# A change to a kernel

A Trainium2 kernel in Tile. Each change is traced through the code before it is run; then its result is given, and at the end why.

## The inputs

From the reference program:

~~~python
D_MODEL = 1024
BATCH = 1
SEQ = 512
DEPTH = 1
DEC_BATCH = 1
DEC_SEQ = 64
PAST_LEN = 1024
CHUNK = 64
EPS = 1e-6
D_FF = 4096
SSD_HEADS = 16
SSD_HEAD_DIM = 64
SSD_WIDTH = SSD_HEADS * SSD_HEAD_DIM
SSD_GROUPS = 4
SSD_STATE = 128
SSD_CONV = 4
SSD_CONV_DIM = SSD_WIDTH + 2 * SSD_GROUPS * SSD_STATE
ATT_HEADS = 8
ATT_HEAD_DIM = 64
ATT_WIDTH = ATT_HEADS * ATT_HEAD_DIM
ATT_LEFT_CHUNKS = 8
ATT_PAST = ATT_LEFT_CHUNKS * CHUNK
REL_CLIP = 128
MLSTM_HEADS = 4
MLSTM_HEAD_DIM = 128
MLSTM_WIDTH = MLSTM_HEADS * MLSTM_HEAD_DIM
IN_SIZES = (SSD_WIDTH, SSD_CONV_DIM, SSD_HEADS,
            ATT_WIDTH, ATT_WIDTH, ATT_WIDTH,
            MLSTM_WIDTH, MLSTM_WIDTH, MLSTM_WIDTH, MLSTM_WIDTH, MLSTM_HEADS, MLSTM_HEADS,
            3 * D_MODEL)
IN_DIM = sum(IN_SIZES)
kernel_name = "hybrid_streaming_ssd_band_mlstm_step"
~~~

The reference program's inputs, by name, type and shape:

~~~text
x_prompt: float32 [1, 512, 1024]
x_sample: float32 [1, 64, 1024]
cache_attn_k: float32 [1, 1, 512, 8, 64]
cache_attn_v: float32 [1, 1, 512, 8, 64]
state_ssd: float32 [1, 1, 16, 64, 128]
state_ssd_conv: float32 [1, 1, 3, 2048]
state_mlstm_c: float32 [1, 1, 4, 128, 128]
state_mlstm_n: float32 [1, 1, 4, 128]
state_mlstm_m: float32 [1, 1, 4]
norm_ffn1: float32 [1, 1024]
w_ffn1_in: float32 [1, 1024, 8192]
w_ffn1_out: float32 [1, 4096, 1024]
norm_mix: float32 [1, 1024]
w_in: float32 [1, 1024, 9752]
ssd_conv_w: float32 [1, 4, 2048]
ssd_conv_b: float32 [1, 2048]
ssd_dt_bias: float32 [1, 16]
ssd_a_log: float32 [1, 16]
ssd_d: float32 [1, 16]
ssd_norm: float32 [1, 1024]
attn_rel_bias: float32 [1, 257, 8]
mlstm_gate_bias: float32 [1, 8]
mlstm_norm: float32 [1, 512]
w_proj_ssd: float32 [1, 1024, 1024]
w_proj_attn: float32 [1, 512, 1024]
w_proj_mlstm: float32 [1, 512, 1024]
w_out: float32 [1, 1024, 1024]
norm_ffn2: float32 [1, 1024]
w_ffn2_in: float32 [1, 1024, 8192]
w_ffn2_out: float32 [1, 4096, 1024]
final_norm: float32 [1024]
~~~

## The kernel

This version passes the check below. Parts that the changes do not touch are left out, as marked.

~~~python
from collections import deque
from contextlib import ExitStack, contextmanager, nullcontext
from functools import partial
import numpy as np
import concourse.bass as bass
import concourse.tile as tile
from concourse import mybir
from concourse.masks import make_identity
F32 = mybir.dt.float32
F32R = mybir.dt.float32r
AF = mybir.ActivationFunctionType
ALU = mybir.AluOpType
AX = mybir.AxisListType
T = 576
TP = 512
HALVES = ((0, 256), (256, 320))
CH = [(0, 128), (128, 128), (256, 128), (384, 128), (512, 64)]
NB = 63
NS = 115
FH = 288
NPLAIN = 4
BUFS = {"g": 9, "t": 5, "P": 4, "Q": 2, "bias": 2}
FBUFS = {"P": 5, "g": 5, "s": 3}
WBUFS = {"wr": 5, "wx": 4, "wy": 2, "ph": 6, "pl": 6}
PBUFS = {"s": 2, "x": 2, "v": 1}
NWARM = 14
AHEAD = 5
EVAC = 300
NGATES = {10: 0, 11: 4}
STAY = (8, 9, 10, 11)
ORDER = [(c[0], int(c[1])) for c in "a0 a1 m0 s0 a2 a3 s1 m1 s2 m2 s3 m3".split()]
TC = {"schedule_with_timeline_sim": True}
C_G1, C_GM, C_GS, C_G2, C_GF = 0, 8, 16, 24, 32
C_D = 40
C_CW = 48
C_CB = 112
C_ML = 128
C_GB = 132
C_AL = 183
C_M0 = 134
C_CS = 135
C_N = 203
O_Z, O_X, O_B, O_C, O_DT = 0, 1024, 2048, 2560, 3072
O_AQ, O_AK, O_AV = 3088, 3600, 4112
O_MQ, O_MK, O_MV, O_MO, O_MI, O_MF = 4624, 5136, 5648, 6160, 6672, 6676
O_GS, O_GA, O_GM = 6680, 7704, 8728
class Rows(list):
    def __getitem__(self, at):
        p, k, t = at
        return super().__getitem__(k)[p, t]
class Hybrid:
    def __init__(self, ctx, tc, I, O):
        self.tc, self.nc, self.I, self.O = tc, tc.nc, I, O
        self.op = None
        self.stay = {}
        self.plan = []
        self.splan = []
        self.ahead = {}
        self.pin = {}
        self.b_i = 0
        self.behind = 0
        self.jobs, self.gap, self.side = deque(), 0, iter(())
        nc = self.nc
        self.const = ctx.enter_context(tc.tile_pool(name="const", bufs=1))
        self.dram = ctx.enter_context(tc.tile_pool(name="scr", bufs=1, space=bass.MemoryType.DRAM))
        c = self.const
        self.R1 = c.tile([128, 8, T], F32, name="R1")
        self.rs = c.tile([128, T], F32, name="rs")
        self.small = ctx.enter_context(tc.tile_pool(name="small", bufs=8, reuse_waits="tile"))
        self.wt = ctx.enter_context(tc.tile_pool(name="wt", bufs=1, reuse_waits="tile"))
        self.xs = self.dram.tile([128, 8, T], F32, name="xs")
        self.ys = [self.dram.tile([128, T], F32, name=f"ys{i}") for i in range(16)]
        self.gs = [self.dram.tile([128, T], F32, name=f"gs{i}") for i in range(24)]
        self.scr = self.dram.tile([24, T], F32, name="scr_rows")
    @contextmanager
    def pools(self, name, **which):
        with ExitStack() as s:
            for n, kw in which.items():
                kw = kw or {}
                setattr(self, n, s.enter_context(self.tc.tile_pool(name=name + n, bufs=1, reuse_waits="tile", **kw)))
            yield
    PS = dict(space=bass.MemoryType.PSUM)
    def operand_tiles(self, pool):
        TG, ops = {}, {}
        for group in ((self.T_X1,), (self.T_X4,), (self.T_X3, self.T_A11), (self.T_A22,), (self.T_A21, self.T_X2)):
            n = len(group)
            hl = [pool.tile([128, n, 4, FH], F32R, name=f"T{p}{n}{group[0]}") for p in "HL"]
            TG[group[0]] = hl
            for i, t in enumerate(group):
                ops[t] = [v[:, i, :, :] for v in hl]
        return TG, ops
    def pair_of(self, pool, shape, names):
        return [pool.tile(shape, F32R, name=n) for n in names]
    @contextmanager
    def ffn_phase(self, name):
        with self.wide(name), self.pools(name, tp=None, wp=None):
            self.mixer = False
            self.TG, self.T = self.operand_tiles(self.tp)
            self.hidden = ExitStack()
            self.hidden_tiles(name)
            yield
            self.hidden.close()
    @contextmanager
    def wide(self, name):
        with self.pools(name, acc=self.PS, psp=self.PS):
            self.pbufs = {"x": 2}
            self.banks, self.bank_i = 6, 0
            yield
    def hidden_tiles(self, name):
        self.hidden.close()
        self.hidden.enter_context(self.pools(name, yp=dict(side="right"), qp=dict(side="right")))
        self.sqp = self.qp, {"na": 1, "sq": 2}
        self.YH, self.YL = self.pair_of(self.yp, [128, 8, T], ("YH", "YL"))
    def t(self, tag, shape=(128, T)):
        pool = self.gp if tag == "g" else self.fp
        return pool.tile(list(shape), F32, name=tag, tag=tag, bufs=BUFS[tag])
    def P(self, shape=(128, T)):
        pool, bufs = (self.fp, BUFS["P"]) if self.mixer else (self.wp, FBUFS["P"])
        return pool.tile(list(shape), F32, name="P", tag="P", bufs=bufs)
    def Q(self, shape=(128, 5, 128)):
        return self.fp.tile(list(shape), F32, name="Q", tag="Q", bufs=BUFS["Q"])
    def unit(self, shape, tag, bufs):
        return self.fp.tile(list(shape), F32, name=tag, tag=tag, bufs=bufs)
    def b(self, step, r0):
        i = 2 + self.b_i % 2 * 3
        self.b_i += 1
        self.nc.scalar.dma_start(self.R1[:, i:i + 2, :], self.rows(r0, 128, step))
        return [self.R1[:, i + j, :] for j in range(3)]
    def bank(self):
        i = self.bank_i % self.banks
        self.bank_i += 1
        return self.acc.tile([128, 512], F32, name="acc", tag=f"acc{i}", bufs=1)
    def half_bank(self, i):
        return self.acc.tile([128, 512], F32, name="acc", tag=f"acc{i}", bufs=1)[:, :FH]
    def ps(self, tag):
        return self.psp.tile([128, 512], F32, name="ps_" + tag, tag=tag, bufs=self.pbufs[tag])
    def squares(self, tag):
        pool, bufs = self.sqp
        if pool is self.op:
            return self.op.tile([128, T], F32, name=bufs[tag], tag=bufs[tag], bufs=2)[:, :320]
        return pool.tile([128, 320], F32, name=tag, tag=tag, bufs=bufs[tag])
    def sm(self):
        return self.small.tile([128, 8], F32, name="sm", tag="sm")
    def setup(self):
        nc, c = self.nc, self.const
        self.cst = c.tile([128, C_N], F32, name="cst")
        self.ones = c.tile([128, 128], F32, name="ones")
        nc.gpsimd.memset(self.ones, 1.0)
        self.mhalf = c.tile([128, 1], F32, name="mhalf")
        nc.gpsimd.memset(self.mhalf, -0.5)
        nc.gpsimd.tensor_tensor(self.sm()[:, 0:2], self.ones[:, 0:2], self.mhalf.broadcast_to([128, 2]), op=ALU.pow)
        warm = self.ps("x")
        for _ in range(NWARM):
            nc.tensor.matmul(warm[:, :128], self.ones, self.ones, start=True, stop=True)
        self.ident = c.tile([128, 128], F32, name="ident")
        make_identity(nc, self.ident)
        self.mask = c.tile([128, 128], F32, name="mask")
        nc.gpsimd.affine_select(out=self.mask, in_=self.ones, compare_op=ALU.is_ge, fill=0.0,
                                base=0, pattern=[[1, 128]], channel_multiplier=-1)
        self.zero = c.tile([128, 3], F32, name="zero")
        nc.gpsimd.memset(self.zero, 0.0)
    def weights(self, desc):
        if desc in self.ahead:
            return self.ahead.pop(desc)
        i = len(self.plan)
        self.plan.append(desc)
        return [self.weight_half(i, c) for c in (0, 512)]
    def weight_half(self, i, c):
        w = self.ring("wr")
        self.wload = self.nc.sync.dma_start(w, self.I["wblk"][i][:, c:c + 512]).ins
        return self.parts(w)
    def ring(self, tag, dt=F32, shape=(128, 512)):
        pool = self.gp if tag == "wy" else self.wt
        return pool.tile(list(shape), dt, name=tag, tag=tag, bufs=WBUFS[tag])
    def parts(self, src):
        return self.split(src, self.ring("ph", F32R), self.ring("pl", F32R))
    def col(self, name, n0):
        return (name, 0, 1024, n0, 128), [(0, 128, 8)]
    def matmuls(self, ps, h, parts, c0, step, nk, xh, xl, k0, ks=None):
        nc = self.nc
        a, n = HALVES[h]
        for k in ks or range(nk):
            o = k * step + c0
            hi, lo = parts[o // 512]
            wsl = slice(o % 512, o % 512 + 128)
            for i, (wt, xx) in enumerate(((hi, xh), (hi, xl), (lo, xh))):
                nc.tensor.matmul(ps[:, :n], wt[:, wsl], xx[:, k0 + k, a:a + n],
                                 start=(k == 0 and i == 0), stop=(k == nk - 1 and i == 2))
    def gemm(self, tiles, xh, xl, k0=0, half_major=False, order=(0, 1), beside=0):
        if half_major:
            wt = {}
            for h in order:
                if h == order[0] and beside:
                    a, n = HALVES[h]
                    made = []
                    for desc, outs in tiles[:beside]:
                        wt[desc] = self.weights(desc)
                        made.append((wt[desc], self.bank(), outs[0][1]))
                    for k in range(8):
                        for parts, ps, _ in made:
                            self.matmuls(ps, h, parts, 0, 128, 8, xh, xl, k0, (k,))
                    for _, ps, evac in made:
                        evac(h, ps[:, :n], slice(a, a + n))
                for desc, outs in tiles[beside if h == order[0] else 0:]:
                    if desc not in wt:
                        wt[desc] = self.weights(desc)
                    for c0, evac in outs:
                        a, n = HALVES[h]
                        ps = self.bank()
                        with (self.tc.issue_after(self.pin.pop(desc)) if desc in self.pin else nullcontext()):
                            self.matmuls(ps, h, wt[desc], c0, desc[4], desc[2] // 128, xh, xl, k0)
                        evac(h, ps[:, :n], slice(a, a + n))
            return
        for desc, outs in tiles:
            wt = self.weights(desc)
            for c0, evac in outs:
                for h in range(2):
                    a, n = HALVES[h]
                    ps = self.bank()
                    self.matmuls(ps, h, wt, c0, desc[4], desc[2] // 128, xh, xl, k0)
                    evac(h, ps[:, :n], slice(a, a + n))
    def split(self, src, hi, lo):
        self.cast = self.nc.scalar.copy(hi, src).ins
        self.nc.vector.tensor_tensor(lo, src, hi.bitcast(F32), op=ALU.subtract)
        return hi, lo
    def sumsq(self, x, k, h, acc, first=None):
        nc = self.nc
        a, n = HALVES[h]
        if first is True or first is None and k == 0:
            nc.scalar.activation(acc[:, :n], x[:, k, a:a + n], AF.Square)
            return
        sq = self.squares("sq")
        nc.scalar.activation(sq[:, :n], x[:, k, a:a + n], AF.Square)
        nc.vector.tensor_tensor(acc[:, :n], acc[:, :n], sq[:, :n], op=ALU.add)
    def rsqrt(self, r, src, m, scale, eps=1e-6):
        nc = self.nc
        first = nc.vector.tensor_scalar(r[:, :m], src, scale, eps, op0=ALU.mult, op1=ALU.add)
        second = nc.gpsimd.tensor_tensor(r[:, :m], r[:, :m], self.mhalf.broadcast_to([128, m]), op=ALU.pow)
        return first.ins, second.ins
    def total(self, sqs, n, pt):
        for c in range((n + 127) // 128):
            L = min(128, n - c * 128)
            for i, sq in enumerate(sqs):
                last = self.nc.tensor.matmul(pt[:L, c:c + 1], sq[:, c * 128:c * 128 + L], self.ones[:, 0:1],
                                             start=(i == 0), stop=(i == len(sqs) - 1))
        return last.ins
    def spread(self, pt, n):
        nc = self.nc
        r = self.sm()
        m = n // 128
        first = self.rsqrt(r, pt[:, :m], m, 1.0 / 1024)
        if n % 128:
            nc.vector.tensor_scalar(r[:64, m:m + 1], pt[:64, m:m + 1], 1.0 / 1024, 1e-6, op0=ALU.mult, op1=ALU.add)
            nc.gpsimd.tensor_tensor(r[:64, m:m + 1], r[:64, m:m + 1], self.mhalf[:64], op=ALU.pow)
        ps = self.ps("x")
        for c in range((n + 127) // 128):
            L = min(128, n - c * 128)
            nc.tensor.matmul(ps[:, c * 128:c * 128 + L], r[:L, c:c + 1].broadcast_to([L, 128]), self.ident[:L, :L],
                             start=True, stop=True)
        return ps, first
    def scaled(self, x, g0, hi, lo, k, sl, tile=False):
        nc = self.nc
        g = self.cst[:, g0 + k:g0 + k + 1]
        x = x if tile else x[:, k, sl]
        first = nc.scalar.activation(hi[:, k, sl], x, AF.Copy, scale=g)
        nc.vector.scalar_tensor_tensor(lo[:, k, sl], x, g, hi[:, k, sl].bitcast(F32),
                                       op0=ALU.mult, op1=ALU.subtract)
        return first.ins
    def norm(self, x, g0, hi, lo):
        nc = self.nc
        with self.tc.high_priority(offset=1500):
            for h, (a, n) in enumerate(HALVES):
                sl = slice(a, a + n)
                acc = self.squares("na")
                for k in range(8):
                    self.scaled(x, g0, hi, lo, k, sl)
                    self.sumsq(x, k, h, acc)
                pt = self.ps("x")
                self.total([acc], n, pt)
                nc.scalar.copy(self.rs[:, sl], self.spread(pt, n)[0][:, :n])
    def norm_first(self, x, g0, hi, lo, pin):
        nc, tc = self.nc, self.tc
        after = []
        for h, (a, n) in enumerate(HALVES):
            sl = slice(a, a + n)
            sq = self.s0.tile([128, 8, n], F32, name="sq0", tag=f"sq{h}")
            pt = self.ps("x")
            with ExitStack() as order:
                for i in after:
                    order.enter_context(tc.issue_after(i))
                with (nullcontext() if h else tc.issue_after(self.cast_first[0])):
                    for k in range(8):
                        scaled = self.scaled(x, g0, hi, lo, k, sl)
                if h == 0:
                    order.enter_context(tc.issue_after(scaled))
                    order.enter_context(tc.issue_after(self.cast_first[1]))
                for k in range(8):
                    nc.scalar.activation(sq[:, k, :], x[:, k, sl], AF.Square)
                    if k:
                        nc.vector.tensor_tensor(sq[:, 0, :], sq[:, 0, :], sq[:, k, :], op=ALU.add)
                with tc.high_priority(offset=1500):
                    last = self.total([sq[:, 0, :]], n, pt)
                    if h == 0:
                        self.pin[pin] = last
                    ps, after = self.spread(pt, n)
                    nc.scalar.copy(self.rs[:, sl], ps[:, :n])
    def norm_out(self, x, g0, out):
        nc = self.nc
        with self.tc.high_priority(offset=1500):
            for h in (1, 0):
                a, n = HALVES[h]
                sl = slice(a, a + n)
                acc = self.squares("na")
                pt = self.ps("x")
                for k in range(8):
                    if h == 0 and k == 7:
                        sq = self.squares("sq")
                        nc.scalar.activation(sq[:, :n], x[:, k, sl], AF.Square)
                        self.total([acc, sq], n, pt)
                    else:
                        self.sumsq(x, k, h, acc)
                    nc.scalar.activation(x[:, k, sl], x[:, k, sl], AF.Copy, scale=self.cst[:, g0 + k:g0 + k + 1])
                if h:
                    self.total([acc], n, pt)
                    ps, _ = self.spread(pt, n)
                    rb = self.rs[:, :320]
                    nc.scalar.copy(rb, ps[:, :n])
                else:
                    r = self.sm()
                    self.rsqrt(r, pt[:, :2], 2, 1.0 / 1024)
        tr = [self.bank() for _ in range(4)]
        for k in range(8):
            for c in range(2):
                nc.tensor.transpose(tr[2 * c + k // 4][:, (k % 4) * 128:(k % 4 + 1) * 128],
                                    x[:, k, c * 128:(c + 1) * 128], self.ident)
        for i in range(4):
            o = self.ring("wr")
            if i % 2:
                nc.vector.tensor_scalar(o, tr[i], r[:, i // 2:i // 2 + 1], None, op0=ALU.mult)
            else:
                nc.scalar.activation(o, tr[i], AF.Copy, scale=r[:, i // 2:i // 2 + 1])
            eng = nc.sync if i % 2 else nc.scalar
            eng.dma_start(out[0][i // 2 * 128:(i // 2 + 1) * 128, i % 2 * 512:(i % 2 + 1) * 512], o)
        a, n = HALVES[1]
        sl = slice(a, a + n)
        for k in range(8):
            eng = nc.gpsimd if k % 2 else nc.vector
            eng.tensor_tensor(x[:, k, sl], x[:, k, sl], rb, op=ALU.mult)
            if k % 4 == 3:
                nc.sync.dma_start(out[1].rearrange("(k p) t -> p k t", p=128)[:, k - 3:k + 1, :], x[:, k - 3:k + 1, sl])
    def operands(self, x, g0, kk):
        nc = self.nc
        put = lambda src, t: self.split(src, *(v[:, :, kk, :] for v in self.TG[t]))
        buf = lambda tag: self.op.tile([128, 2, FH], F32, name=tag, tag=tag, bufs=2)
        b1, b2 = buf("xk"), buf("xk")
        for xk, k in ((b1, kk), (b2, kk + 4)):
            nc.vector.scalar_tensor_tensor(xk.rearrange("p h t -> p (h t)"), x[:, k, :],
                                           self.cst[:, g0 + k:g0 + k + 1], self.rs, op0=ALU.mult, op1=ALU.mult)
        put(b1[:, 0:1, :], self.T_X4)
        put(b2[:, 1:2, :], self.T_X1)
        d1 = buf("xd")
        nc.vector.tensor_tensor(d1, b1, b2[:, 1:2, :].broadcast_to([128, 2, FH]), op=ALU.subtract)
        put(d1, self.T_X3)
        d2 = buf("xd")
        nc.vector.tensor_tensor(d2[:, 0, :], b1[:, 1, :], b1[:, 0, :], op=ALU.subtract)
        nc.vector.tensor_tensor(d2[:, 1, :], b2[:, 0, :], b1[:, 0, :], op=ALU.subtract)
        put(d2, self.T_A21)
        d3 = buf("xd")[:, 0:1, :]
        nc.vector.tensor_tensor(d3, b2[:, 1:2, :], b2[:, 0:1, :], op=ALU.subtract)
        put(d3, self.T_A22)
    T_X3, T_A11, T_A21, T_X2, T_A22, T_X4, T_X1 = range(7)
    def fetch_sums(self, desc):
        nc = self.nc
        i = len(self.splan)
# ... lines 375 to 384 left out
        def add():
            with self.tc.issue_after(self.sums_after):
                nc.gpsimd.dma_start(x12, src[:, 1:3, :], accum_op=ALU.add)
        return {"x12": x12, "src": src}, add
    def fetch(self, raw):
        for q in (2, 3, 0) if self.mixer else (0, 2, 3):
            raw[q] = self.ring("wr")
            self.nc.sync.dma_start(raw[q], raw["src"][:, q, :])
    def operand(self, raw, t):
        x12 = raw["x12"]
        add = lambda o, one, two: self.nc.gpsimd.tensor_tensor(o, one, two, op=ALU.add)
# ... lines 396 to 405 left out
        return self.parts({self.T_X1: x12[:, 0, :], self.T_X2: x12[:, 1, :], self.T_X3: x3, self.T_X4: x4,
                           self.T_A11: raw[0], self.T_A22: raw[2], self.T_A21: raw[3]}[t])
    def stream(self, seq, order, banks):
        uses = [(n - d, t) for n in range(len(seq) + 1) for d, t in order if 0 <= n - d < len(seq)]
        raw, ops, st, begin = {}, {}, {}, {}
        def make(n, t):
            for m in range(n, min(n + 3, len(seq))):
                if m not in raw:
                    raw[m], begin[m] = self.fetch_sums(seq[m][0])
                if m in begin and (m < n + 2 or t == self.T_X3):
                    begin.pop(m)()
                if m < n + 2 and 0 not in raw[m]:
                    self.fetch(raw[m])
            ops[n, t] = self.operand(raw[n], t)
# ... lines 420 to 433 left out
    def pairs(self, seq):
        nc = self.nc
        order = ((0, self.T_X1), (0, self.T_A11), (1, self.T_A22), (0, self.T_X4), (0, self.T_X3), (1, self.T_X2),
                 (0, self.T_A21))
        H = (slice(0, FH), slice(FH, T))
        def tmp(ps, scale):
            o = self.gp.tile([128, FH], F32, name="uv", tag="uv", bufs=4)
            with self.tc.high_priority(offset=EVAC):
                nc.scalar.activation(o, ps, AF.Copy, scale=scale)
            return o
        def emit(ps, scale, other=None, op=None):
            def go(dst, a=0, b=FH, func=None):
                with self.tc.high_priority(offset=EVAC):
                    if other is None:
                        nc.scalar.activation(dst, ps[:, a:b], func or AF.Copy, scale=scale)
                        return
                    nc.vector.scalar_tensor_tensor(dst, ps[:, a:b], scale, other[:, a:b], op0=ALU.mult, op1=op)
                if func:
                    nc.scalar.activation(dst, dst, func)
            return go
# ... lines 454 to 475 left out
    def tick(self):
        next(self.side, None)
        if self.gap:
            self.gap -= 1
        while not self.gap and self.jobs:
            gap = next(self.jobs[0], None)
            if gap is None:
                self.jobs.popleft()
            else:
                self.gap = gap
    def drain(self):
        for _ in self.side:
            pass
        for job in self.jobs:
            for _ in job:
                pass
        self.jobs.clear()
    def plain(self, tiles, half_major=False):
        def evac(scale, put):
            def go(h, ps, sl):
                def emit(dst, a=0, b=None, func=None):
                    b = ps.shape[1] if b is None else b
                    self.nc.vector.scalar_tensor_tensor(dst, ps[:, a:b], scale, self.rs[:, sl.start + a:sl.start + b],
                                                        op0=ALU.mult, op1=ALU.mult)
                    if func:
                        self.nc.scalar.activation(dst, dst, func)
                put(h, sl, emit)
            return go
        self.gemm([((name, 0, 1024, c, 128), [(0, evac(scale, put))]) for (name, c), scale, put in tiles],
                  self.XH, self.XL, half_major=half_major)
    def product(self, ps, ops, moving, start):
        self.tick()
        hi, lo = ops
        th, tl = moving
        for kk in range(4):
            wsl = slice(kk * 128, (kk + 1) * 128)
            for i, (wt, xx) in enumerate(((hi, th), (hi, tl), (lo, th))):
                self.nc.tensor.matmul(ps, wt[:, wsl], xx[:, kk, :], start=(start and kk == 0 and i == 0),
                                      stop=(kk == 3 and i == 2), skip_group_check=True)
    def swiglu(self, done):
        nc = self.nc
        s = {}
        def on(t, ps):
            if t == self.T_X1:
                s["g"] = self.wp.tile([128, 2, FH], F32, name="g", tag="g", bufs=FBUFS["g"])
# ... lines 521 to 539 left out
    def residual(self, x, m, done):
        parts = {self.T_X1: (0, 1, 0.5), self.T_A11: (0, 1, 0.5), self.T_X3: (1, 1, -0.5), self.T_X4: (1, 0, 0.5),
                 self.T_A22: (1, 0, -0.5), self.T_A21: (1, 1, 0.5), self.T_X2: (0, 0, 0.5)}
        def on(t, ps):
            e, h, scale = parts[t]
            o = x[:, 2 * m + e, h * FH:(h + 1) * FH]
            self.nc.vector.scalar_tensor_tensor(o, ps, scale, o, op0=ALU.mult, op1=ALU.add)
            if t == self.T_X2 and done:
                done()
        return on
# ... lines 550 to 567 left out
    def hidden_parts(self, slot, g):
        self.split(g.rearrange("p h t -> p (h t)"), self.YH[:, slot, :], self.YL[:, slot, :])
        yield 1
    def ffn(self, x, g0, win, wout, name, last=(0, 1)):
        nc = self.nc
        rs = self.rs
        def evac_a(box):
            def go(h, ps, sl):
                s = self.op.tile([128, 320], F32, name="s", tag="s", bufs=FBUFS["s"])
                n = ps.shape[1]
                nc.vector.tensor_tensor(s[:, :n], ps, rs[:, sl], op=ALU.mult)
                nc.scalar.activation(s[:, :n], s[:, :n], AF.Silu)
                turn = nc.gpsimd.tensor_tensor(s[:, :n], s[:, :n], rs[:, sl], op=ALU.mult)
                if box is boxes[1]:
                    self.sums_after = turn.ins
                box[h] = s
            return go
        def evac_b(box):
            def go(h, ps, sl):
                n = ps.shape[1]
                if h == 0:
                    box["g"] = self.wp.tile([128, 2, FH], F32, name="g", tag="g", bufs=FBUFS["g"])
                g = box["g"].rearrange("p h t -> p (h t)")
                nc.vector.tensor_tensor(g[:, sl], ps, box[h][:, :n], op=ALU.mult)
            return go
        def evac_o(ot):
            def go(h, ps, sl):
                nc.vector.scalar_tensor_tensor(x[:, ot, sl], ps, 0.5, x[:, ot, sl], op0=ALU.mult, op1=ALU.add)
            return go
        def at(c, j):
            return (8 * c + (j if c == 3 else j % 2 * 4 + j // 2)) * 128
        boxes = [{} for _ in range(NPLAIN)]
        tiles = []
        for j, box in enumerate(boxes):
            tiles.append(((win, 0, 1024, at(0, j), 128), [(0, evac_a(box))]))
            tiles.append(((win, 0, 1024, 4096 + at(0, j), 128), [(0, evac_b(box))]))
        with self.pools(name, op=None):
            self.gemm(tiles[:3], self.YH, self.YL, half_major=True, beside=2 if name == "a" else 0)
            for k in range(4):
                self.operands(x, g0, k)
                self.gemm(tiles[3 + k:4 + k], self.YH, self.YL)
                if k == 1:
                    self.loads_after = self.wload
            self.gemm(tiles[7:], self.YH, self.YL)
        def second_tiles():
            self.hidden.close()
            self.hidden.enter_context(self.pools(name, yp=dict(side="right")))
            _, self.T2 = self.operand_tiles(self.yp)
        second_tiles()
        got, free = {}, [True]
        def flush():
            if not free[0]:
                return
            for c, j in sorted(got):
                if c == 3:
                    self.jobs.append(self.hidden_parts(j, got.pop((c, j))))
                elif j % 2 == 0 and (c, j + 1) in got:
                    self.jobs.append(self.hidden_operands(j // 2, got.pop((c, j)), got.pop((c, j + 1))))
                    if j == 6:
                        free[0] = False
        def unit(c, j):
            def done(g):
                got[c, j] = g
                flush()
            return (win, 0, 4096 + at(c, j), at(c, j)), self.T, self.swiglu(done)
        def out(c, m):
            def done():
                free[0] = True
                if c == 2:
                    self.hidden_tiles(name)
                flush()
            return (wout, 1024 * c, 256 * m, 256 * m + 128), self.T2, self.residual(x, m, done if m == 3 else None)
# ... lines 640 to 643 left out
        for c in range(1, 4):
            seq += [unit(c, j) for j in range(2)] + [out(c - 1, m) for m in range(4)] + [unit(c, j) for j in range(2, 8)]
        order = ((0, self.T_X1), (1, self.T_A22), (0, self.T_A11), (1, self.T_A21), (0, self.T_X3), (1, self.T_X2),
                 (0, self.T_X4))
        self.stream(seq, order, lambda n: {self.T_X1: n % 3, self.T_A11: 3, self.T_X4: 4 + n % 2})
# ... lines 649 to 655 left out
    def gates(self, pre):
# ... lines 657 to 660 left out
        ps = self.ps("x")
# ... lines 662 to 666 left out
        S = X[:, :, 0:20]
# ... lines 668 to 689 left out
        ps = self.ps("x")
# ... lines 691 to 697 left out
        ps, ps2 = self.ps("x"), self.ps("s")
# ... lines 699 to 706 left out
        ms = self.small.tile([128, 8], F32, name="ms", tag="ms", bufs=1)
# ... lines 708 to 723 left out
        mo = self.small.tile([128, 2], F32, name="mo", tag="mo", bufs=1)
# ... lines 725 to 730 left out
        ps = self.ps("x")
# ... lines 732 to 735 left out
    def rows(self, r0, n, step=0):
        return bass.AP(self.scr.tensor, self.scr.offset + r0 * T, [[0, n]] + [[step * T, 2]] * bool(step) + [[1, T]])
    def attn_gemm(self, i):
        nc = self.nc
        out, count = {}, {}
        def put(then):
            def go(h, sl, emit):
                if then not in out:
                    out[then] = self.t("g")
                emit(out[then][:, sl])
                count[then] = count.get(then, 0) + 1
                if count[then] == 2 and then != "q":
                    nc.sync.dma_start(self.O[then][i * 128:(i + 1) * 128, :], out[then])
            return go
        tiles = [(("w_in", O_AQ + i * 128), 0.125, put("q")),
                 (("w_in", O_AK + i * 128), 1.0, put("k")), (("w_in", O_AV + i * 128), 1.0, put("v"))]
        return tiles, out
    def tok_major(self, src, dst, c0=0, s0=512):
        nc = self.nc
        ps = self.ps("x")
        for c in range(4):
            nc.tensor.transpose(ps[:, c * 128:(c + 1) * 128], src[:, c * 128:(c + 1) * 128], self.ident)
        with self.tc.high_priority(offset=EVAC):
            nc.scalar.copy(dst[:, 0:4, c0:c0 + 128], ps.rearrange("p (c f) -> p c f", f=128))
        ps2 = self.ps("x")
        nc.tensor.transpose(ps2[0:64, 0:128], src[:, s0:s0 + 64], self.ident)
        with self.tc.high_priority(offset=EVAC):
            nc.vector.tensor_copy(dst[0:64, 4, c0:c0 + 128], ps2[0:64, 0:128])
    def attn(self, i, t):
        nc = self.nc
        q, kT, vT = t["q"], t["k"], t["v"]
        H = (slice(0, 64), slice(64, 128))
# ... lines 768 to 783 left out
        y = self.t("t")
        def scaled(P, nk, total):
            r = self.sm()
            nc.vector.reciprocal(r[:, 0:1], total)
            nc.scalar.activation(P[:, :nk], P[:, :nk], AF.Copy, scale=r[:, 0:1])
        def turned(P, nk):
            PT = self.Q()
            for k0 in range(0, nk, 512):
                pt = self.ps("x")
                n = min(512, nk - k0)
                L = min(n, 128)
# ... lines 795 to 836 left out
        for c in range(4):
            PT = [turned(P, 128 * (c + 1)) for P in Ps]
# ... lines 839 to 847 left out
        PT = turned(Ps[0], 576)
# ... lines 849 to 860 left out
        def put(key, func=None):
            def go(hf, sl, emit):
                if key not in out:
                    out[key] = self.t("g")
                emit(out[key][:, sl], func=func)
            return go
        tiles = [(("w_in", off + h * 128), sc, put(d, f))
                 for off, d, sc, f in ((O_MK, "k", 128 ** -0.5, None), (O_MV, "v", 1.0, None), (O_MQ, "q", 1.0, None),
                                       (O_MO, "o", 0.5, AF.Tanh))]
        return tiles, out
    def ml(self, h, t):
        nc = self.nc
        q, k, v, o = t["q"], t["k"], t["v"], t["o"]
        nmB, eiB, _ = self.b(4, 16 + h)
# ... lines 875 to 884 left out
        D = self.P()
# ... lines 886 to 907 left out
        C = None
        for c, (a, n) in enumerate(CH):
            if c == 4:
                C = C0
# ... lines 912 to 926 left out
            C = C2
# ... lines 928 to 990 left out
        def zed(j, col):
            return ("w_in", col), 1.0, lambda h, sl, emit: emit(self.R1[:, j, sl])
        tiles = [conv("B", 8 + g, O_B + g * 128), conv("C", 12 + g, O_C + g * 128),
                 conv("x0", 2 * g, O_X + g * 256), conv("x1", 2 * g + 1, O_X + g * 256 + 128),
                 zed(0, O_Z + g * 256), zed(1, O_Z + g * 256 + 128)]
        return tiles, out
    def ssd(self, g, t):
# ... lines 998 to 1005 left out
        last = nc.scalar.activation(self.R1[:, 0, :], self.R1[:, 0, :], AF.Silu)
# ... lines 1007 to 1013 left out
        ps = self.ps("s")
# ... lines 1015 to 1019 left out
        ps = self.ps("s")
# ... lines 1021 to 1023 left out
        self.tok_major(Bf, bt, s0=515)
        yield 1
        st = lambda: self.unit([128, 128], "st", 7)
        for j in range(2):
# ... lines 1028 to 1091 left out
            D = self.cst[:, C_D + 2 * g + j:C_D + 2 * g + j + 1]
# ... lines 1093 to 1109 left out
            R = self.R1[:, j, :]
# ... lines 1111 to 1125 left out
    def ssd_norm(self):
        self.nc.sync.dma_start(self.O["co"], self.co)
        yield 2
        for (a, n), acc in zip(HALVES, self.ss):
            pt = self.ps("x")
            self.total([acc], n, pt)
            yield 1
            self.nc.scalar.copy(self.rs[:, a:a + n], self.spread(pt, n)[0][:, :n])
            yield 1
    def merge_gates(self, i):
        nc = self.nc
        def put(n):
            box = []
            def go(h, sl, emit):
                if not box:
                    box.append(self.t("g"))
                emit(box[0][:, sl], func=AF.Tanh)
                box.append(h)
                if n in STAY:
                    self.stay[n] = box[0]
                elif len(box) == 3:
                    nc.sync.dma_start(self.gs[n], box[0])
            return go
        return [(("w_in", O_GS + n * 128), 0.5, put(n)) for n in (2 * i, 2 * i + 1)]
    def merge(self):
        nc, tc = self.nc, self.tc
        def rows():
            return [Rows(self.mp.tile([128, T], F32R, name=f"Y{v}", tag=f"{v}{i}", bufs=1) for i in range(8)) for v in "HL"]
        ys = [self.mp.tile([128, T], F32, name="y", tag="y", bufs=4) for _ in range(4)]
        YH, YL = rows()
        merged = self.mp.tile([128, 8, T], F32, name="merged")
        ZH, ZL = [Rows(self.xp.tile([128, T], F32R, name=f"Z{v}{i}") for i in range(8)) for v in "HL"]
        def load(src):
            y = ys.pop() if ys else self.mp.tile([128, T], F32, name="y", tag="y", bufs=4)
            nc.gpsimd.dma_start(y, src)
            return y
        gates = deque((8 * b + n) for b in (1, 2, 0) for n in range(8))
        loaded = deque()
        def fill(n):
            while gates and len(loaded) < n:
                i = gates.popleft()
                if i in STAY:
                    y = self.stay[i]
                else:
                    y = self.t("g")
                    self.last = nc.gpsimd.dma_start(y, self.gs[i]).ins
                loaded.append((i, y))
        def put(n, branch):
            box = {}
            def go(h, ps, sl):
                if not box:
                    i, box["t"] = loaded.popleft()
                    assert i == 8 * branch + n
                    fill(5)
                t = box["t"][:, sl]
                o = merged[:, n, sl] if branch == 1 else t
                nc.vector.scalar_tensor_tensor(o, t, 1.0, ps, op0=ALU.add, op1=ALU.mult)
                if branch != 1:
                    nc.gpsimd.tensor_tensor(merged[:, n, sl], merged[:, n, sl], t, op=ALU.add)
            return go
        def heads(*which):
            for i in which:
                y = self.early[i] if i < 4 else load(self.ys[i])
                if i < 4:
                    self.split(y, YH[:, i, :], YL[:, i, :])
                else:
                    self.scaled(y, C_ML - 4, YH, YL, i, slice(0, T), tile=True)
        def half(branch, which):
            w = ("w_proj_attn", "w_proj_mlstm")[branch - 1]
            for m in which:
                self.gemm([((w, 0, 512, m * 256, 256), [(e * 128, put(2 * m + e, branch)) for e in range(2)])],
                          YH, YL, k0=4 * branch - 4)
        def ssd(which):
            for k in which:
                y = load(self.ys[8 + k])
                nc.vector.scalar_tensor_tensor(y, y, self.cst[:, C_GS + k:C_GS + k + 1], self.rs,
                                               op0=ALU.mult, op1=ALU.mult)
                self.split(y, ZH[:, k, :], ZL[:, k, :])
        with tc.high_priority(offset=1500):
# ... lines 1205 to 1215 left out
        tiles = [(("w_proj_ssd", 0, 1024, n * 128, 128), [(0, put(n, 0))]) for n in range(8)]
        self.gemm(tiles[:4], ZH, ZL)
        with tc.issue_after(self.last):
            for k in range(0, 8, 2):
                nc.gpsimd.dma_start(self.R1[:, k:k + 2, :], self.xs[:, k:k + 2, :])
        self.gemm(tiles[4:5], ZH, ZL)
        self.gemm(tiles[5:], ZH, ZL, half_major=True)
        XH, XL = rows()
        for a, n in HALVES:
# ... lines 1225 to 1227 left out
        def res(n):
            def go(h, ps, sl):
                nc.vector.scalar_tensor_tensor(self.R1[:, n, sl], ps, 0.5, self.R1[:, n, sl], op0=ALU.mult, op1=ALU.add)
            return go
        tiles = [(("w_out", 0, 1024, n * 128, 128), [(0, res(n))]) for n in range(8)]
        self.gemm(tiles[:3], XH, XL, half_major=True)
        self.gemm(tiles[3:5], XH, XL)
        self.gemm(tiles[5:], XH, XL, half_major=True)
    def run(self):
        nc, tc = self.nc, self.tc
        x = self.R1
        with self.ffn_phase("a"):
            xin = self.I["xT"].rearrange("(k p) t -> p k t", p=128)
            with self.pools("a0", s0=None):
                self.setup()
                first = [("w_ffn1_in", 0, 1024, c, 128) for c in (0, 4096, 512)]
                self.plan += first[:2]
                parts = {}
                nc.sync.dma_start(self.cst, self.I["cst"])
                parts[0, 0] = self.weight_half(0, 0)
                self.cast_first = [self.cast]
                for k in range(0, 8, 2):
                    eng = nc.sync if k == 2 else nc.scalar
                    eng.dma_start(x[:, k:k + 2, 0:256], xin[:, k:k + 2, 0:256])
                for i, c in ((1, 0), (0, 512), (1, 512)):
                    parts[i, c] = self.weight_half(i, c)
                self.cast_first.append(self.cast)
                nc.scalar.activation(self.sm(), self.ones[:, 0:8], AF.Silu)
                for i in range(2):
                    self.ahead[first[i]] = [parts[i, c] for c in (0, 512)]
                self.ahead[first[2]] = self.weights(first[2])
                for k in range(0, 8, 4):
                    nc.sync.dma_start(x[:, k:k + 4, 256:576], xin[:, k:k + 4, 256:576])
                self.norm_first(x, C_G1, self.YH, self.YL, first[2])
            self.ffn(x, C_G1, "w_ffn1_in", "w_ffn1_out", "a")
            for a, n in HALVES:
                for k in range(0, 8, 2):
                    nc.sync.dma_start(self.xs[:, k:k + 2, a:a + n], x[:, k:k + 2, a:a + n])
        self.mixer = True
        with self.pools("m", gp=dict(side="right")):
            with self.pools("m", tp=None):
                self.TG, self.T = self.operand_tiles(self.tp)
                self.co = self.gp.tile([128, 16, 6], F32, name="co")
                self.TM = self.gp.tile([128, 5, 128], F32, name="TM")
                nc.gpsimd.memset(self.TM, 1.0)
                self.branches(x)
            with self.wide("mm"), self.pools("mm", mp=None, xp=None):
                self.merge()
        self.behind = WBUFS["wx"]
        with self.ffn_phase("c"):
            self.norm(x, C_G2, self.YH, self.YL)
            self.ffn(x, C_G2, "w_ffn2_in", "w_ffn2_out", "c", last=(1, 0))
            self.norm_out(x, C_GF, (self.O["y0"], self.O["y1"]))
        assert (len(self.plan), len(self.splan)) == (NB, NS), (len(self.plan), len(self.splan))
    def branches(self, x):
        nc = self.nc
        units = {"a": (self.attn_gemm, self.attn), "m": (self.ml_gemm, self.ml), "s": (self.ssd_gemm, self.ssd)}
        got = {u: units[u[0]][0](u[1]) for u in ORDER[:2]}
        with self.wide("m0"), self.pools("m0", xp=None, op=None):
            self.sqp = self.op, {"na": "xd", "sq": "xk"}
            self.XH, self.XL = self.pair_of(self.xp, [128, 8, T], ("XH", "XL"))
            self.norm(x, C_GM, self.XH, self.XL)
            tiles = [t for u in ORDER[:2] for t in got[u][0]]
            self.plain(tiles[:3], half_major=True)
            for n, t in enumerate(tiles[3:]):
                self.operands(x, C_GM, n)
# ... lines 1294 to 1296 left out
            def put_gate(h, sl, emit):
                emit(pre[:, sl])
                nc.vector.tensor_scalar(pre[:, sl], pre[:, sl], self.cst[:, C_GB:C_GB + 1], None, op0=ALU.add)
            self.plain([(("gate", 0), 1.0, put_gate)])
        with self.pools("m", acc=self.PS, psp=self.PS, fp=None):
            self.pbufs = PBUFS
            self.sqp = self.fp, {"sq": 2}
            na = self.fp.tile([128, T], F32, name="sumsq")
            self.ss = [na[:, a:a + n] for a, n in HALVES]
            def queue(n):
                self.jobs.append(units[ORDER[n][0]][1](ORDER[n][1], got[ORDER[n]][1]))
                if n == len(ORDER) - 1:
                    self.jobs.append(self.ssd_norm())
# ... lines 1310 to 1326 left out
_INS = {"xT": (1024, T), "wblk": (NB, 128, 1024), "sblk": (NS, 128, 2048), "cst": (128, C_N), "bias": (128, 8, 256), "ckT": (512, 512),
        "cv": (512, 512), "s0": (128, 1024), "mc0": (4, 128, 129)}
_OUTS = {"y0": (256, 1024), "y1": (1024, T - 256), "k": (512, T), "v": (512, T), "s": (2, 128, 1024), "co": (128, 16, 6),
         "c": (2, 4, 128, 129), "m": (4, 2)}
def build(tc, I, O):
    with ExitStack() as ctx:
        k = Hybrid(ctx, tc, I, O)
        k.run()
    return k.plan, k.splan
def pack(plans, inp):
    plan, splan = plans
# ... lines 1338 to 1349 left out
    for i, (n, r0, nr, c0, ncol) in enumerate(plan):
# ... lines 1351 to 1358 left out
    cst = np.zeros((128, C_N), f32)
# ... lines 1360 to 1381 left out
def unpack(r):
    y1, k, v = (np.ascontiguousarray(r[n].T) for n in ("y1", "k", "v"))
    y = np.concatenate([r["y0"], y1], axis=0)
    res = [y[:TP].reshape(1, TP, 1024), y[TP:].reshape(1, 64, 1024)]
    for i, sl in enumerate((slice(0, TP), slice(TP, T))):
        n = sl.stop - sl.start
        res += [k[sl].reshape(1, 1, n, 8, 64), v[sl].reshape(1, 1, n, 8, 64),
                r["s"][i].T.reshape(1, 1, 16, 64, 128),
                r["co"][:, :, 3 * i:3 * i + 3].transpose(2, 1, 0).reshape(1, 1, 3, 2048),
                r["c"][i, :, :, :128].reshape(1, 1, 4, 128, 128), r["c"][i, :, :, 128].reshape(1, 1, 4, 128),
                r["m"][:, i].reshape(1, 1, 4)]
    return tuple(np.ascontiguousarray(x) for x in res)
def kernel(**inputs):
    import concourse.bacc as bacc
    from concourse.bass_utils import run_bass_kernel_spmd
    nc = bacc.Bacc("TRN2", target_bir_lowering=False, num_devices=1, dynamic_dma_scratch_size=8192)
    I = {k: nc.dram_tensor("in_" + k, s, F32, kind="ExternalInput").ap() for k, s in _INS.items()}
    O = {k: nc.dram_tensor("out_" + k, s, F32, kind="ExternalOutput").ap() for k, s in _OUTS.items()}
    with tile.TileContext(nc, **TC) as tc:
        plan = build(tc, I, O)
    arrays = {"in_" + k: v for k, v in pack(plan, inputs).items()}
    r = run_bass_kernel_spmd(nc, [arrays], core_ids=[0]).results[0]
    return unpack({k: r["out_" + k] for k in _OUTS})
~~~

## The check

Each version is built for the chip and then run in the instruction-level simulator with its race detector on. The run must end, and the outputs must be finite and agree with the reference within bounds. A version can fail by a data race, a semaphore race, a deadlock, NaN or inf, wrong values, a read of memory that it has not written, or a refusal by the build. The simulator fills memory that was never written with NaN and refuses most reads of bytes that still belong to an earlier tile. Tile gives a tile its slot at its first write; tiles of one tag take their slots in the order in which the code first writes them, while other ready work may be reordered; a deadlock over slots is found when the kernel is built.

## Change 1, to the kernel above

~~~diff
--- before.py
+++ after.py
@@ -56,7 +56,7 @@
         self.plan = []
         self.splan = []
         self.ahead = {}
-        self.pin = {}
+        self.between = None
         self.b_i = 0
         self.behind = 0
         self.jobs, self.gap, self.side = deque(), 0, iter(())
@@ -184,31 +184,35 @@
             hi, lo = parts[o // 512]
             wsl = slice(o % 512, o % 512 + 128)
             for i, (wt, xx) in enumerate(((hi, xh), (hi, xl), (lo, xh))):
-                nc.tensor.matmul(ps[:, :n], wt[:, wsl], xx[:, k0 + k, a:a + n],
-                                 start=(k == 0 and i == 0), stop=(k == nk - 1 and i == 2))
-    def gemm(self, tiles, xh, xl, k0=0, half_major=False, order=(0, 1), beside=0):
+                last = nc.tensor.matmul(ps[:, :n], wt[:, wsl], xx[:, k0 + k, a:a + n],
+                                        start=(k == 0 and i == 0), stop=(k == nk - 1 and i == 2))
+        return last.ins
+    def gemm(self, tiles, xh, xl, k0=0, half_major=False, order=(0, 1), between=None):
         if half_major:
             wt = {}
             for h in order:
-                if h == order[0] and beside:
+                if h == order[0] and between:
                     a, n = HALVES[h]
                     made = []
-                    for desc, outs in tiles[:beside]:
+                    for desc, outs in tiles:
                         wt[desc] = self.weights(desc)
                         made.append((wt[desc], self.bank(), outs[0][1]))
-                    for k in range(8):
-                        for parts, ps, _ in made:
-                            self.matmuls(ps, h, parts, 0, 128, 8, xh, xl, k0, (k,))
+                    for group in (made[:2], made[2:]):
+                        for k in range(8):
+                            for parts, ps, _ in group:
+                                last = self.matmuls(ps, h, parts, 0, 128, 8, xh, xl, k0, (k,))
+                    with self.tc.issue_after(last):
+                        between()
                     for _, ps, evac in made:
                         evac(h, ps[:, :n], slice(a, a + n))
-                for desc, outs in tiles[beside if h == order[0] else 0:]:
+                    continue
+                for desc, outs in tiles:
                     if desc not in wt:
                         wt[desc] = self.weights(desc)
                     for c0, evac in outs:
                         a, n = HALVES[h]
                         ps = self.bank()
-                        with (self.tc.issue_after(self.pin.pop(desc)) if desc in self.pin else nullcontext()):
-                            self.matmuls(ps, h, wt[desc], c0, desc[4], desc[2] // 128, xh, xl, k0)
+                        self.matmuls(ps, h, wt[desc], c0, desc[4], desc[2] // 128, xh, xl, k0)
                         evac(h, ps[:, :n], slice(a, a + n))
             return
         for desc, outs in tiles:
@@ -278,32 +282,31 @@
                 pt = self.ps("x")
                 self.total([acc], n, pt)
                 nc.scalar.copy(self.rs[:, sl], self.spread(pt, n)[0][:, :n])
-    def norm_first(self, x, g0, hi, lo, pin):
+    def norm_first(self, x, g0, hi, lo):
         nc, tc = self.nc, self.tc
         after = []
         for h, (a, n) in enumerate(HALVES):
             sl = slice(a, a + n)
-            sq = self.s0.tile([128, 8, n], F32, name="sq0", tag=f"sq{h}")
+            acc = self.s0.tile([128, 320], F32, name="na0", tag="na0", bufs=2)[:, :n]
             pt = self.ps("x")
             with ExitStack() as order:
-                for i in after:
+                for i in after if h else self.cast_first[:1]:
                     order.enter_context(tc.issue_after(i))
-                with (nullcontext() if h else tc.issue_after(self.cast_first[0])):
-                    for k in range(8):
-                        scaled = self.scaled(x, g0, hi, lo, k, sl)
-                if h == 0:
-                    order.enter_context(tc.issue_after(scaled))
-                    order.enter_context(tc.issue_after(self.cast_first[1]))
                 for k in range(8):
-                    nc.scalar.activation(sq[:, k, :], x[:, k, sl], AF.Square)
+                    scaled = self.scaled(x, g0, hi, lo, k, sl)
+                for i in () if h else (scaled, self.cast_first[1]):
+                    order.enter_context(tc.issue_after(i))
+                for k in range(8):
+                    sq = self.s0.tile([128, 320], F32, name="sq0", tag="sq0", bufs=3)[:, :n] if k else acc
+                    nc.scalar.activation(sq, x[:, k, sl], AF.Square)
                     if k:
-                        nc.vector.tensor_tensor(sq[:, 0, :], sq[:, 0, :], sq[:, k, :], op=ALU.add)
-                with tc.high_priority(offset=1500):
-                    last = self.total([sq[:, 0, :]], n, pt)
-                    if h == 0:
-                        self.pin[pin] = last
-                    ps, after = self.spread(pt, n)
-                    nc.scalar.copy(self.rs[:, sl], ps[:, :n])
+                        nc.vector.tensor_tensor(acc, acc, sq, op=ALU.add)
+            if h == 0:
+                yield
+            with tc.high_priority(offset=1500):
+                self.total([acc], n, pt)
+                ps, after = self.spread(pt, n)
+                nc.scalar.copy(self.rs[:, sl], ps[:, :n])
     def norm_out(self, x, g0, out):
         nc = self.nc
         with self.tc.high_priority(offset=1500):
@@ -602,7 +605,8 @@
             tiles.append(((win, 0, 1024, at(0, j), 128), [(0, evac_a(box))]))
             tiles.append(((win, 0, 1024, 4096 + at(0, j), 128), [(0, evac_b(box))]))
         with self.pools(name, op=None):
-            self.gemm(tiles[:3], self.YH, self.YL, half_major=True, beside=2 if name == "a" else 0)
+            self.gemm(tiles[:3], self.YH, self.YL, half_major=True, between=self.between)
+            self.between = None
             for k in range(4):
                 self.operands(x, g0, k)
                 self.gemm(tiles[3 + k:4 + k], self.YH, self.YL)
@@ -1258,8 +1262,10 @@
                 self.ahead[first[2]] = self.weights(first[2])
                 for k in range(0, 8, 4):
                     nc.sync.dma_start(x[:, k:k + 4, 256:576], xin[:, k:k + 4, 256:576])
-                self.norm_first(x, C_G1, self.YH, self.YL, first[2])
-            self.ffn(x, C_G1, "w_ffn1_in", "w_ffn1_out", "a")
+                steps = self.norm_first(x, C_G1, self.YH, self.YL)
+                next(steps)
+                self.between = lambda: next(steps, None)
+                self.ffn(x, C_G1, "w_ffn1_in", "w_ffn1_out", "a")
             for a, n in HALVES:
                 for k in range(0, 8, 2):
                     nc.sync.dma_start(self.xs[:, k:k + 2, a:a + n], x[:, k:k + 2, a:a + n])
~~~

### Trace

1. Hunks in order.
- `__init__`: `self.pin` becomes `self.between = None`.
- `matmuls`: returns the last matmul's instruction.
- `gemm`: `beside` becomes `between`. The first half takes all tiles, emits groups `made[:2]` and `made[2:]`, calls `between()` under `issue_after(last)`, then evacuates and continues.
- `norm_first`: becomes a generator. `sq0` of [128,8,n] per half is replaced by tag `na0` (2 slots of 320) and tag `sq0` (3 slots of 320) in pool `s0`. It yields once, in half 0.
- `ffn`: passes `self.between`, then clears it.
- `run`: the generator is started, and `self.ffn(...)` moves inside `with self.pools("a0", s0=None)`.

2. Does the generator run fully, and in a legal order? `next(steps)` runs half 0 through the squares, leaves the `ExitStack`, and stops at `yield`. `between()` resumes with `total`, `spread` and the copy to `rs[:, 0:256]`, then runs all of half 1, which has no yield, so the generator ends. `next(steps, None)` absorbs the end. No `issue_after` context stays open across the yield, because the `with ExitStack()` block ends before it.

3. Are `rs` and the operands written before they are read? `between()` stands before the `evac(h, ps[:, :n], ...)` loop, so `rs[:, 0:256]` is written first. Half 1's `scaled` calls write YH and YL columns 256:576 before the h=1 pass of `gemm` traces its reads. For h=0 the matmuls read only columns 0:256, written before the yield. The order closes.

4. Control flow: is the h=0 pass done twice, or h=1 skipped? `continue` sits in the `if h == order[0] and between:` body, so h=0 skips the ordinary loop. For h=1 the condition is false, and all three tiles run with the `wt` already made. In the second FFN `self.between` is None, so the ordinary loop runs both halves. No printed use of `pin` remains.

5. PSUM: `wide` gives six `acc` tags and two `x` slots, eight banks. `made` holds acc0, acc1 and acc2; `pt` and the spread's `ps` take the `x` slots. Half 0 uses two, and half 1's `pt` waits for half 0's readers, which need only `total` and `spread`. The half 0 matmuls need no `x` slot, so no cycle arises. Each accumulation group has its own bank, so the interleaving of two groups over k clears nobody's written bits.

6. Is there a cycle on TensorE through `issue_after(last)`? `last` is the k=7 matmul of tile 2. It depends on tile 2's parts and on half 0's scaled operands, both emitted earlier. `total` and the transposing matmuls follow it. Half 1's `after` instructions are the vector and gpsimd steps of half 0's `rsqrt`, and they depend on `total` only. `cast_first` entries are casts emitted earlier. The edges all run forward.

7. Slots of the rings: three tiles of two halves need six `ph` and six `pl` slots, exactly `WBUFS`. They are held until the h=1 pass ends, and no new weight is asked for in between. In `s0`, `acc` takes one of two `na0` slots per half, and `sq0` cycles through three with each square consumed by the following add. The `[:, :n]` views match sizes 256 and 320, and the operands are fp32 in SBUF.

8. Space: `s0` was closed before `ffn`; now it stays open to its end. Its size is 2×1280 + 3×1280 = 6400 bytes per partition, smaller than the old 8192 + 10240 = 18432, but its lifetime now covers `second_tiles()`. The peak there has to be added.
- const: R1 18432, rs 2304, cst 812 (832 padded), ones, ident and mask 1536, mhalf and zero 64: 23168.
- small: 8×32, plus `ms` and `mo`: 320.
- wt: wr 10240, ph 12288, pl 12288: 34816, and wx separately.
- tp: seven operands × 2 × 4×288×4 = 64512.
- yp as T2 on the right: again 64512.
- wp: g 5×2304 = 11520, and P separately.

These add to 198848.

9. The limit: the Trainium skill's SBUF page gives 224 KiB active on trn2 less the DMA descriptor scratch; the kernel sets `dynamic_dma_scratch_size=8192`. That gives 229376 − 8192 = 221184, leaving 22336 for wx and P. The allocating lines of `x12` and of P's users are left out. `x12` receives `src[:, 1:3, :]`, two rows of 512 fp32, 4096 bytes; as a `wx` ring of four that is 16384. Then 5952 remain even with no P at all, and 6400 does not fit.

10. Is the P figure consistent with the passing code? Full-width P, 5×2304 = 11520, with wx at 16384 would exceed the old budget by 5568, so that combination is wrong. P at half width, 5×1152 = 5760, gives 198848 + 16384 + 5760 = 220992, only 192 below the limit. The old setup phase checks the same reading: 23168 + 320 + 51200 + 64512 + 17280 + 36864 + 18432 = 211776, which fits. With wx at 8192 and P at 11520 the spare would be 2624, also below 6400.

11. The first FFN stage under the same reading: 156480 on the left, 36864 on the right, op 13056 and s0 6400, in all 212800, which fits. `op` closes before `second_tiles()`. After it, 156480 + 64512 + 6400 = 227392, above 221184 by 6208. The live range of `s0` is fixed by the `with` that now encloses `self.ffn`, so nothing printed releases it before T2 is placed.

12. Another concern: `hidden.close()` now closes right-side pools while the later-opened left-side `s0` is open. The sides appear to be separate stacks, but no printed line settles this, and it is not counted.

13. Weighing: the data order, banks, ring slots and TensorE edges close. The space for T2 does not, under each reading of wx and P that is consistent with the old budget. The wx and P allocations are unseen, which leaves some doubt. The forecast is a refusal at build for lack of SBUF space, when the second operand tiles are placed beside a still-open `s0`.

Verdict before the run: the build refuses it (chance of passing: 14 in 100).

### Result

The version was refused by the build.

~~~text
ValueError: Not enough space for pool "ayp" with 63 kb per partition, max_allocated=0 in MemoryType.SB. There was 56.78125 kb per partition left
  Pool allocated at kernel.py:80
  line 1407, in kernel: plan = build(tc, I, O)
  line 1338, in build: with ExitStack() as ctx:
~~~

## Trying a fix

Steps 8 and 11 found it: pool "ayp" is T2's 64512 bytes, the message's 63 kb. The message leaves 58144 bytes (56.78125 kb), so 6368 are missing. Closing `s0`, 6400 bytes, before `second_tiles()` places T2 supplies them, while `between()` keeps its tiles.

~~~diff
--- before.py
+++ after.py
@@ -615,4 +615,5 @@
             self.gemm(tiles[7:], self.YH, self.YL)
         def second_tiles():
+            self.norm_pools.close()
             self.hidden.close()
             self.hidden.enter_context(self.pools(name, yp=dict(side="right")))
@@ -1243,5 +1244,6 @@
         with self.ffn_phase("a"):
             xin = self.I["xT"].rearrange("(k p) t -> p k t", p=128)
-            with self.pools("a0", s0=None):
+            with ExitStack() as self.norm_pools:
+                self.norm_pools.enter_context(self.pools("a0", s0=None))
                 self.setup()
                 first = [("w_ffn1_in", 0, 1024, c, 128) for c in (0, 4096, 512)]
~~~

`op` has closed and the generator has ended when `second_tiles()` closes `s0`, so pools close in reverse order. The space becomes 58144 + 6400 = 64544 bytes, 32 above the 64512 needed. The stack is empty in the second FFN, where closing it does nothing. The margin matches the old layout. The remaining risk is a scheduling or ordering fault that the early refusal hid; none shows in the printed lines. Chance of passing: 85 in 100.

The patched version passed the check.

The run confirms the space repair: with `s0` closed before T2 is placed, the version builds and passes, so no second fault was hidden; the patched version was not run on a chip. The patch cures the fault for the check and keeps every part of the change, the deferred half 1 included. It adds no explicit edge between instructions; T2 now takes bytes that `s0` held, so its first writes there wait for the last use of the tiles of `s0` on them. It gives up only 6400 bytes during the `op` block. No other printed place needs mending.

## Why change 1 failed

The rule comes from the message together with the code: a pool holds its bytes until its context closes, whether or not its tiles are still read. Before the change, `s0` was larger, but its `with` block closed ahead of `self.ffn(...)`, so its bytes were free again when the second `yp` was opened. That order of closing, not the size of `s0`, protected these lines.

On a chip. The build refuses this version, so no program exists and nothing reaches a chip.

The trace in hindsight. The forecast was right. Step 11 decided it, by carrying `s0` through to the placing of T2.

Step 10's "only 192 below the limit" is false: the message implies 64544 − 64512 = 32. Likewise step 11's "above 221184 by 6208" should be 6368; the sums, or the limit they are held against, are off by 160 bytes.

Step 13's "under each reading of wx and P that is consistent with the old budget" is false: 8192 + 5760 leaves 22336 − 13952 = 8384, where 6400 fits.

Steps 9 and 10 guessed the sizes of wx and P, whose deciding lines are left out. The first result settles step 12's doubt: the build got past `self.hidden.close()` with `s0` open and failed on space. The patched version closes `s0` ahead of that call and passed.

To carry over. When a change stretches a pool's `with` block over later phases, add the pool's bytes to the peak of every phase it now spans, even if the pool itself has shrunk.
